# A change to a kernel

A Trainium2 kernel in Tile. Each change is traced through the code before it is run; then its result is given, and at the end why.

## The inputs

From the reference program:

~~~python
D_MODEL = 1024
BATCH = 1
SEQ = 512
DEPTH = 2
CHUNK = 64
N_A_LAYERS = max(1, DEPTH // 2)
N_B_LAYERS = DEPTH - N_A_LAYERS
A_HEADS = 16
A_HEAD_DIM = D_MODEL // A_HEADS
A_LEFT_CHUNKS = 8
A_BAND = (A_LEFT_CHUNKS + 1) * CHUNK
A_MAX_REL = 2 * CHUNK
B_HEADS = 16
B_NOPE_DIM = 64
B_ROPE_DIM = 32
B_V_DIM = 64
B_Q_LORA = 384
B_KV_LORA = 256
ROPE_THETA = 10000.0
Q_BLOCK = 128
FFN_DIM = 2816
CONV_WIDTH = 3
NORM_EPS = 1e-6
NEG_INF = -1e30
DEPTH_2 = 1
EPS = 1e-6
DA_HEADS = 8
DA_HEAD_DIM = 64
DA_WIDTH = DA_HEADS * 2 * DA_HEAD_DIM
ML_HEADS = 4
ML_WIDTH = D_MODEL
ML_HEAD_DIM = ML_WIDTH // ML_HEADS
CONV_WIDTH_2 = 4
D_FF = 2816
FFN_RES = 0.5
N_MOD = 9
_drawn_inputs = setup_inputs
def setup_inputs(seed=0):
    out = dict(first_inputs(seed))
    for name, value in second_inputs(seed + 1).items():
        if name != "x":
            out[name + "_2"] = value
    return out
def setup_inputs(seed=0):
    import zlib
    import numpy as np
    out = dict(_drawn_inputs(seed))
    spreads = {}
    factors = {'norm1_g': 8.0,
     'norm2_g': 5.805,
     'kv_mod_b': 8.0,
     'kv_norm_g': 8.0,
     'b_kv_lat_norm_g': 8.0,
     'b_q_norm_g': 8.0,
     'f_conv_b': 6.303,
     'final_g': 2.865,
     'lambda_q1_2': 45.939,
     'lambda_k1_2': 64.0,
     'lambda_q2_2': 14.592,
     'g_subln_2': 50.846,
     'conv_b_2': 8.0,
     'ml_skip_2': 95.714,
     'g_mlnorm_2': 79.021,
     'g_ff2_2': 11.09,
     'g_ff1_2': 5.992}
    for name, (base, spread) in spreads.items():
        noise = np.random.default_rng([zlib.crc32(name.encode()), seed]).standard_normal(out[name].shape)
        drawn = base * np.exp(spread * noise) if base else spread * noise
        out[name] = __import__('jax').numpy.asarray(drawn.astype(out[name].dtype))
    for name, factor in factors.items():
        out[name] = (out[name] * factor).astype(out[name].dtype)
    return out
~~~

## The kernel

This version passes the check below. Parts that the changes do not touch are left out, as marked.

~~~python
import math
from contextlib import ExitStack
import numpy as np
import concourse.bass as bass
import concourse.tile as tile
from concourse import mybir
from concourse.masks import make_identity
from concourse._compat import with_exitstack
F32 = mybir.dt.float32
F32R = mybir.dt.float32r
I32 = mybir.dt.int32
AF = mybir.ActivationFunctionType
ALU = mybir.AluOpType
PSUM = bass.MemoryType.PSUM
T = 512
P = 128
# ... lines 17 to 19 left out
KF = 22
# ... lines 21 to 27 left out
_COLS = [
    ("mod_b0", 48), ("norm1_g0", 8), ("mod_b1", 48), ("kv_mod_b", 16), ("b_ada", 72),
    ("norm1_g1", 8), ("norm2_g0", 8), ("norm2_g1", 8),
# ... lines 31 to 42 left out
def _blocks(w):
    k, n = w.shape
    return np.ascontiguousarray(
        w.reshape(k // P, P, n // P, P).transpose(2, 1, 0, 3).reshape(n // P, P, k)
    )
def _group(b, g):
    n, p, k = b.shape
    return np.ascontiguousarray(b.reshape(n // g, g, p, k).transpose(0, 2, 1, 3).reshape(n // g, p, g * k))
def _slab(w, cols, kts):
    k, n = w.shape
    a = w.reshape(k // P // kts, kts, P, n // cols, cols).transpose(3, 0, 2, 1, 4)
    return np.ascontiguousarray(a.reshape(n // cols, k // P // kts, P, kts * cols))
def _tail(w):
    return _group(_blocks(w[-TAIL * P:]), 4)
def _rows(w, k0, k1, g):
    return _group(_blocks(w[k0 * P:k1 * P]), g)
# ... lines 59 to 63 left out
def _consts():
# ... lines 65 to 73 left out
    dcos = np.cos(ang.astype(np.float64)).astype(np.float32).T[freq]
    dsin = np.sin(ang.astype(np.float64)).astype(np.float32).T[freq] * sign[:, None]
    ropec = np.ascontiguousarray(np.stack([dcos, dsin]))
    t = np.arange(T)
    first = (t % CH) == 0
    scanm = np.ascontiguousarray(np.stack([
# ... lines 80 to 96 left out
    return dict(ropec=ropec, scanm=scanm, slr=np.ascontiguousarray(np.stack([sl, sr])),
                pl=np.ascontiguousarray(pl.reshape(4, 7 * P)), tri=np.ascontiguousarray(tri)), invf, dcm
def layout(i):
    i = {k: np.asarray(v) for k, v in i.items()}
    o, invf, dcm = _consts()
    o["x"] = np.ascontiguousarray(i["x"][0].T.reshape(KD, P, T))
    o["c"] = np.ascontiguousarray(np.concatenate([i["c"], i["c_2"]], 0))
    o["pos"] = np.ascontiguousarray(i["positions"].reshape(1, T))
    o["mod"] = np.ascontiguousarray(np.concatenate(
        [w.T.reshape(-1, P, D) for w in (i["mod_w"][0], i["mod_w"][1], i["kv_mod_w"], i["w_ada_2"][0])], 0))
    vec = {
        "mod_b0": i["mod_b"][0], "mod_b1": i["mod_b"][1], "kv_mod_b": i["kv_mod_b"], "b_ada": i["b_ada_2"][0],
        "norm1_g0": i["norm1_g"][0], "norm1_g1": i["norm1_g"][1], "norm2_g0": i["norm2_g"][0],
        "norm2_g1": i["norm2_g"][1], "kv_norm_g": i["kv_norm_g"], "lat_g": i["b_kv_lat_norm_g"],
# ... lines 111 to 115 left out
        "b_if": np.concatenate([i["b_if_2"][0], np.zeros(P - 8, np.float32)]), "dcm": dcm.T.reshape(-1),
    }
    o["par"] = np.ascontiguousarray(
        np.concatenate([vec[n].reshape(w, P).T for n, w in _COLS], 1).astype(np.float32))
    wqkv = i["a_wqkv"][0]
    bq, bk = _blocks(wqkv[:, :1024]), _blocks(wqkv[:, 1024:2048])
    o["wqk"] = np.ascontiguousarray(np.stack([bq, bk], 1).reshape(16, P, D))
    o["wv"] = np.ascontiguousarray(wqkv[:, 2048:].reshape(KD, P, 1024))
    rel = np.clip(np.arange(P)[:, None] - (np.arange(T)[None, :] - 384), -128, 128) + 128
    o["bias"] = np.ascontiguousarray(i["a_rel_bias"][0][:, rel])
    o["wo"], o["wot"] = _rows(i["a_wo"][0], 0, 6, 1), _tail(i["a_wo"][0])
    for l in range(2):
        o[f"fin{l}"] = _blocks(i["f_win"][l])
        _down(o, f"fout{l}", i["f_wout"][l])
# ... lines 130 to 139 stand in the diff
        o[f"w{n}u"] = _blocks(i[f"w{n}_up_2"][0])
        _down(o, f"w{n}d", i[f"w{n}_down_2"][0])
    win = i["w_in_2"][0]
    perm = np.concatenate([np.r_[0:16, 32:48, 16:32, 48:64] + 64 * j for j in range(16)])
    dq, dk = _blocks(win[:, :1024][:, perm]), _blocks(win[:, 1024:2048][:, perm])
    o["dqk"] = np.ascontiguousarray(np.stack([dq, dk], 1).reshape(16, P, D))
    o["dv"] = _slab(win[:, 2048:3072], 256, 4)
    for j, n in enumerate(("wxm", "wop", "wga", "wgb")):
        o[n] = _blocks(win[:, 3072 + 1024 * j: 4096 + 1024 * j])
    for n in ("q", "k", "v"):
        w = i[f"w_m{n}_2"][0]
        o[f"wm{n}"] = np.ascontiguousarray(np.stack([_group(_blocks(w[h]), 2)[0] for h in range(4)]))
    wif = i["w_if_2"][0].reshape(3, 4, 2, P, 8).transpose(3, 0, 1, 2, 4)
    o["wif"] = np.ascontiguousarray(wif.reshape(P, 24, 8))
    o["wpa"] = _blocks(i["w_proj_a_2"][0])
    o["wpb"] = _blocks(i["w_proj_b_2"][0])
    o["wout"], o["woutt"] = _rows(i["w_out_2"][0], 0, 6, 1), _tail(i["w_out_2"][0])
    o["lam"] = np.ascontiguousarray(np.concatenate(
        [i[f"lambda_{n}_2"] for n in ("q1", "k1", "q2", "k2")], 0))
    return o
FULL = slice(0, T)
HALVES = (slice(0, T // 2), slice(T // 2, T))
class _Norm:
    def __init__(self, k, gs, sh):
        self.k, self.gs, self.sh = k, gs, sh
        self.accs = [k.tmp(tag="acc", bufs=3) for _ in range(2)]
        self.r, self.t = k.norm_tmps()
        self.u = [k.hl(k.gp, "u", 16) for _ in range(KD)]
    def stat(self, j, cs, fast=False):
# ... lines 169 to 188 left out
class _Norm2(_Norm):
    def __init__(self, k, g, gs, sh):
# ... lines 191 to 194 left out
        self.accs2 = [self.accs.pop(), k.tmp(tag="acc", bufs=3)]
        self.r1 = k.tmp(tag="rr", bufs=2)
# ... lines 197 to 205 left out
        ps = k.colsum([(a, k.epsones) for a in self.accs] + [(a, k.ones) for a in self.accs2], cs)
        k.rsqrt(self.r, ps, D, cs, self.t, eps=(k.eps2, EPS * EPS))
# ... lines 208 to 211 left out
        for cs in HALVES:
# ... lines 213 to 216 left out
class _NormOut(_Norm):
    def __init__(self, k, g):
        self.k, self.g = k, g
        self.accs = [k.tmp(tag="acc", bufs=3) for _ in range(2)]
# ... lines 221 to 227 left out
class _K:
# ... lines 229 to 232 left out
        self.gp = pool("gp")
        self.ps = pool("ps", space=PSUM)
# ... lines 235 to 238 left out
    def tmp(self, shape=(P, T), dt=F32, tag="tmp", bufs=6):
        return self.gp.tile(list(shape), dt, tag=tag, bufs=bufs, name=tag)
    def pg(self, n=T, tag="g"):
        return self.ps.tile([P, n], F32, tag=tag, bufs={"g": 3, "s": 2, "t": 2, "o": 1}[tag], name="ps_" + tag)
    def wload(self, ap, n=1024):
        nc = self.nc
        r = self.gp.tile([P, 1024], F32, tag="wr", bufs=4, name="wr")
        nc.sync.dma_start(r[:, :n], ap)
        h = self.gp.tile([P, 1024], F32R, tag="wh", bufs=3, name="wh")
        l = self.gp.tile([P, 1024], F32R, tag="wl", bufs=3, name="wl")
        nc.scalar.copy(h[:, :n], r[:, :n])
        nc.vector.tensor_tensor(l[:, :n], r[:, :n], h[:, :n].bitcast(F32), ALU.subtract)
        return h, l
    def mm3(self, ps, wh, wl, xh, xl, start, stop):
        mm = self.nc.tensor.matmul
        mm(ps, wh, xh, start=start, stop=False)
        mm(ps, wh, xl, start=False, stop=False)
        mm(ps, wl, xh, start=False, stop=stop)
    def gemm(self, w, acts, off=0, tag="g"):
        ps = self.pg(tag=tag)
        n = len(acts)
        for k, (xh, xl) in enumerate(acts):
            s = slice(off + k * P, off + k * P + P)
            self.mm3(ps, w[0][:, s], w[1][:, s], xh, xl, k == 0, k == n - 1)
        return ps
    def split(self, src, h, l):
        self.nc.scalar.copy(h, src)
        self.nc.vector.tensor_tensor(l, src, h.bitcast(F32), ALU.subtract)
    def hl(self, pool, tag, bufs, src=None):
        h = pool.tile([P, T], F32R, tag=tag, bufs=bufs, name=tag + "h")
        l = pool.tile([P, T], F32R, tag=tag, bufs=bufs, name=tag + "l")
        if src is not None:
            self.split(src, h, l)
        return h, l
    def run_bg(self, n):
        for _ in range(min(n, len(self.bg))):
            self.bg.pop(0)()
    def sq(self, acc, j, src, cs=FULL, scale=1.0, eng=None, first=False):
# ... lines 277 to 279 left out
        s = self.tmp(tag="sq", bufs=2)
        ins = nc.scalar.activation(s[:, cs], src[:, cs], AF.Square, scale=scale)
        (eng or nc.vector).tensor_tensor(acc[:, cs], acc[:, cs], s[:, cs], ALU.add)
        return ins
    def colsum(self, accs, cs=FULL, tag="s"):
        ps = self.pg(tag=tag)[:, :cs.stop - cs.start]
        for n, (acc, w) in enumerate(accs):
# ... lines 287 to 291 left out
    def rsqrt(self, r, ms, dim, cs, tmp, eps=None):
        nc = self.nc
        r, t = r[:, cs], tmp[:, cs]
# ... lines 295 to 298 left out
        nc.vector.scalar_tensor_tensor(t, ms, (eps[1] if eps else EPS) * dim, t, ALU.add, ALU.mult)
        nc.vector.scalar_tensor_tensor(r, t, 1.5, r, ALU.add, ALU.mult)
    def norm_tmps(self):
        return self.tmp(tag="rr", bufs=2), self.tmp(tag="nt", bufs=1)
    def norm_mod(self, src, r, gs, sh, h, l, cs=FULL, eng=None):
        nc = self.nc
        eng = eng or nc.vector
        t = self.tmp(tag="tn", bufs=2)[:, cs]
        nc.vector.scalar_tensor_tensor(t, src[:, cs], gs, r[:, cs], ALU.mult, ALU.mult)
        if sh is None:
            self.split(t, h[:, cs], l[:, cs])
        else:
            nc.scalar.activation(h[:, cs], t, AF.Identity, bias=sh)
            if eng is nc.gpsimd:
                nc.scalar.activation(t, t, AF.Identity, bias=sh)
                eng.tensor_tensor(l[:, cs], t, h[:, cs].bitcast(F32), ALU.subtract)
            else:
                eng.scalar_tensor_tensor(l[:, cs], t, sh, h[:, cs].bitcast(F32), ALU.add, ALU.subtract)
    def latent_norm(self, src, dim, g):
        acc = self.tmp(tag="acc", bufs=3)
        for j, t in enumerate(src):
            ins = self.sq(acc, j, t, first=j == 0)
            if j == 0:
                self.lnexp(ins)
        r, t = self.norm_tmps()
        self.rsqrt(r, self.colsum([(acc, self.ones)]), dim, FULL, t)
        out = []
        for j, t in enumerate(src):
            x = self.hl(self.gp, "u", 16)
# ... lines 328 to 340 stand in the diff
            for j in range(8):
                ps = self.pg(tag="gsgtgstg"[j])[:, :T // 2]
# ... lines 343 to 349 stand in the diff
            norm.apply(cs)
    def resid(self, j, ps, g, cs=FULL):
        self.nc.vector.scalar_tensor_tensor(self.h[j][:, cs], ps, g, self.h[j][:, cs], ALU.mult, ALU.add)
    def gemm_halves(self, ws, acts):
        pss = [self.pg() for _ in ws]
        for cs in HALVES:
            for w, ps in zip(ws, pss):
                for k, (xh, xl) in enumerate(acts):
                    s = slice(k * P, k * P + P)
                    self.mm3(ps[:, cs], w[0][:, s], w[1][:, s], xh[:, cs], xl[:, cs], k == 0, k == len(acts) - 1)
        return pss
    def gemv(self, j, cact, bias):
        nc = self.nc
        w = self.gp.tile([P, D], F32, tag="wr", bufs=4, name="wr")
        nc.sync.dma_start(w, self.a["mod"][j])
        nc.vector.tensor_tensor_reduce(w, w, cact, 1.0, 0.0, ALU.mult, ALU.add, accum_out=self.mods[:, j:j + 1])
        nc.vector.tensor_tensor(self.mods[:, j:j + 1], self.mods[:, j:j + 1], bias, ALU.add)
    def gain_scale(self, sc, g):
        nc = self.nc
        o = self.gp.tile([P, 8], F32, tag="gs", bufs=3, name="gs")
        nc.vector.scalar_tensor_tensor(o, sc, 1.0, g, ALU.add, ALU.mult)
        return o
    def softmax(self, pool, s, n, add, scale, pn):
# ... lines 373 to 375 left out
        nc.vector.tensor_tensor_reduce(p[:, :n], s[:, :n], add, -scale, BIG, ALU.add, ALU.min, accum_out=st[:, 0:1])
        nc.scalar.activation(p[:, :n], p[:, :n], AF.Exp, bias=st[:, 0:1], scale=-1.0, accum_out=st[:, 1:2])
        nc.vector.reciprocal(st[:, 2:3], st[:, 1:2])
        return p, st
    def head(self, pool, probs, v, m):
        nc = self.nc
        pth = pool.tile([P, 13, P], F32R, tag="pth", bufs=2, name="pth")
        ptl = pool.tile([P, 13, P], F32R, tag="ptl", bufs=2, name="ptl")
        for i in range(4):
            p = probs(i)
            t = self.pg(tag="t")
            for j in range(i + 1):
                nc.tensor.transpose(t[:, j * P:(j + 1) * P], p[:, j * P:(j + 1) * P], self.ident)
# ... lines 389 to 408 stand in the diff
        oo = []
        for p in range(8):
            if p < 7:
                t = self.tmp(tag="tn", bufs=2)
                self.nc.sync.dma_start(t, dram[p])
            else:
                t = self.o32
            oo.append(self.hl(self.gp, "u", 16, t))
        return oo
    def build(self):
        nc, a, gp = self.nc, self.a, self.gp
# ... lines 420 to 437 left out
        with self.tc.tile_pool(name="ca", bufs=1) as ca:
# ... lines 439 to 442 left out
            m0, m1 = (lambda j: self.mods[:, 8 * j:8 * j + 8]), (lambda j: self.mods[:, 48 + 8 * j:56 + 8 * j])
            mk, ada = (lambda j: self.mods[:, 96 + 8 * j:104 + 8 * j]), (lambda j: self.mods[:, 112 + 8 * j:120 + 8 * j])
            norm = self.block_a(cact, m0)
# ... lines 446 to 448 left out
            with self.tc.tile_pool(name="pr", bufs=1) as pr:
                self.rope_tables(pr)
                norm = self.conv_ffn(0, norm, m0(5), 4, lambda: self.norm_of("kv_norm_g", mk(1), mk(0)))
                cact = self.c_act(ca, 1)
                norm = self.mla(norm, m1)
            self.bg = self.gemv_jobs(cact, [(j, 112, "b_ada") for j in range(112, 184)])
            norm = self.conv_ffn(1, norm, m1(5), 4, lambda: _Norm2(
                self, self.col("final_g", 0, 8), self.gain_scale(ada(1), self.col("g_ff1", 0, 8)), ada(0)))
        norm = self.swiglu("1", norm, ada(2), lambda: self.norm_of("g_mix", ada(4), ada(3)))
        norm = self.mix(norm, ada)
        self.swiglu("2", norm, ada(8), lambda: _NormOut(self, self.col("g_final", 0, 8)))
    def c_act(self, ca, j):
        nc = self.nc
        row = self.gp.tile([P, 1024], F32, tag="wr", bufs=4, name="crow")[0:1]
# ... lines 463 to 465 left out
        for q in range(2):
            s = slice(q * 512, q * 512 + 512)
            ps = self.pg()
            nc.tensor.matmul(ps, self.ones[0:1, :], row[:, s], start=True, stop=True)
            nc.scalar.copy(c[:, s], ps)
# ... lines 471 to 473 left out
    def norm_of(self, g, sc, sh):
        return _Norm(self, self.gain_scale(sc, self.col(g, 0, 8)), sh)
    def dump(self, name, tiles):
        if self.dbg and name in self.dbg:
            for k, t in enumerate(tiles):
                self.nc.sync.dma_start(self.dbg[name][k], t)
    def block_a(self, cact, m0):
        nc, a, gp = self.nc, self.a, self.gp
        gs = gp.tile([P, 8], F32, tag="gs", bufs=3, name="gs")
        norm = _Norm(self, gs, m0(0))
        u = norm.u
        with self.tc.tile_pool(name="pa", bufs=1) as pa:
            v32 = pa.tile([P, 4, 1024], F32, tag="v32", name="v32")
            def modulation(k):
                for j in (8 + k, k):
                    self.gemv(j, cact, self.col("mod_b0", j))
                nc.vector.scalar_tensor_tensor(gs[:, k:k + 1], self.mods[:, 8 + k:9 + k], 1.0,
                                               self.col("norm1_g0", k), ALU.add, ALU.mult)
            for cs in HALVES:
# ... lines 493 to 497 left out
                if not cs.start:
                    modulation(0)
                    w = self.wload(a["wv"][0])
            nc.sync.dma_start(self.par[:, 56:], a["par"][:, 56:])
            banks = [self.pg(tag=c) for c in "gggsstto"]
            vps = [banks[2 * t:2 * t + 2] for t in range(4)]
            for k in range(KD):
                if k:
                    modulation(k)
                    w = self.wload(a["wv"][k])
                h, l = u[k]
                for q, cs in enumerate(HALVES):
                    norm.one(k, gs, cs)
                    for t in (2 * q, 2 * q + 1):
                        ts = slice(t * P, t * P + P)
                        for c in range(2):
                            ns = slice(c * 512, c * 512 + 512)
                            self.mm3(vps[t][c], h[:, ts], l[:, ts], w[0][:, ns], w[1][:, ns], k == 0, k == KD - 1)
            for t in range(4):
                for c in range(2):
                    cs = slice(c * 512, c * 512 + 512)
                    nc.scalar.copy(v32[:, t, cs], vps[t][c])
            self.bg = self.gemv_jobs(cact, [(j, 0, "mod_b0") for j in range(16, 40)])
            od = [self.dp.tile([P, T], F32, tag=f"oa{p}", name=f"oa{p}") for p in range(7)]
            def project(p):
                wq = self.wload(a["wqk"][2 * p])
                ps = self.gemm(wq, u)
                qh, ql = self.hl(pa, "q", 4)
                nc.scalar.activation(qh, ps, AF.Copy, scale=0.125)
                nc.vector.scalar_tensor_tensor(ql, ps, 0.125, qh.bitcast(F32), ALU.mult, ALU.subtract)
                wk = self.wload(a["wqk"][2 * p + 1])
                k = self.hl(pa, "k", 4, self.gemm(wk, u))
                return (qh, ql), k, self.vsplit(pa, v32[:, :, p * P:p * P + P])
            nxt = project(0)
            for p in range(8):
                (qh, ql), (kh, kl), v = nxt
                for e in range(2):
                    b = pa.tile([P, T], F32, tag="b", bufs=2, name="b")
                    nc.sync.dma_start(b, a["bias"][2 * p + e])
                    nc.gpsimd.memset(b[0:64, 448:512], NEG)
                    rs = slice(64 * e, 64 * e + 64)
                    def probs(i):
                        n = P * (i + 1)
                        s = self.pg(tag="s")
                        qs = slice(i * P, i * P + P)
                        self.mm3(s[:, :n], qh[rs, qs], ql[rs, qs], kh[rs, :n], kl[rs, :n], True, True)
                        pr, st = self.softmax(pa, s, n, b[:, 384 - P * i:512], 1.0, 4)
                        nc.vector.tensor_scalar(pr[:, :n], pr[:, :n], st[:, 2:3], None, ALU.mult)
                        return pr
                    self.pair_out(pa, od, p, self.head(pa, probs, [x[:, :, rs] for x in v], 64), e)
# ... lines 548 to 558 stand in the diff
            self.resid(j, self.gemm(x, oo[:6]), gate[:, j:j + 1])
        norm = mk_norm()
        self.tail(tw, oo[6:], gate, norm)
        return norm
    def conv_ffn(self, l, norm, gate, nbg, mk_norm):
        nc, a, gp = self.nc, self.a, self.gp
        u = norm.u
        cw = lambda tap, j: self.col(f"cw{l}", 44 * tap + j)
        def hidden(pf, f, hid):
            ws = [self.wload(a[f"fin{l}"][f + KF * half]) for half in range(2)]
            pss = self.gemm_halves(ws, u) if f == 0 else None
            y = []
            for half in range(2):
                j = f + KF * half
                ps = pss[half] if pss else self.gemm(ws[half], u)
                t = pf.tile([P, T], F32, tag="cv", bufs=6, name="cv")
                nc.scalar.activation(t, ps, AF.Identity, bias=self.col(f"cb{l}", j), scale=cw(2, j))
                nc.vector.scalar_tensor_tensor(t[:, 1:], ps[:, :T - 1], cw(1, j), t[:, 1:], ALU.mult, ALU.add)
                nc.vector.scalar_tensor_tensor(t[:, 2:], ps[:, :T - 2], cw(0, j), t[:, 2:], ALU.mult, ALU.add)
                y.append(t)
            nc.scalar.activation(y[0], y[0], AF.Silu)
            nc.vector.tensor_tensor(y[0], y[0], y[1], ALU.mult)
            hid.append(self.hl(pf, "hid", 24, y[0]))
            self.run_bg(nbg)
        norm = self.ffn(hidden, f"fout{l}", gate, mk_norm)
        self.dump(f"hf{l}", self.h)
        return norm
    def ffn(self, hidden, wd, gate, mk_norm):
        with self.tc.tile_pool(name="pf", bufs=1) as pf:
            for pi, (f0, f1) in enumerate(PARTS):
                hid = []
# ... lines 590 to 596 stand in the diff
                n, g = f1 - f0, 8 // (f1 - f0)
                for j in range(8):
                    if j % g == 0:
                        w = self.wload(self.a[f"{wd}{pi}"][j // g])
                    self.resid(j, self.gemm(w, hid, (j % g) * n * P), gate[:, j:j + 1])
            self.run_bg(1000)
# ... lines 603 to 609 stand in the diff
        t = pool.tile([P, T], F32, tag="rt", bufs=2, name="rt")
# ... lines 611 to 617 stand in the diff
        nc.gpsimd.memset(hpi, math.pi / 2)
        sgn = pr.tile([P, 1], F32, tag="sgn", name="sgn")
        nc.gpsimd.memset(sgn, 1.0)
        for g in range(4):
            nc.gpsimd.affine_select(sgn[32 * g:32 * g + 32], sgn[32 * g:32 * g + 32], pattern=[[0, 1]],
                                    compare_op=ALU.is_ge, fill=-1.0, base=-16, channel_multiplier=1)
        self.cos = pr.tile([P, T], F32, tag="cos", name="cos")
        self.sin = pr.tile([P, T], F32, tag="sin", name="sin")
        with self.tc.tile_pool(name="pq", bufs=1) as pool:
            pi32 = pool.tile([P, T], I32, tag="pos", name="pos")
            nc.sync.dma_start(pi32, a["pos"].to_broadcast([P, T]))
# ... lines 629 to 633 left out
            nc.vector.tensor_scalar(n, ang, 1.0 / (2 * math.pi), magic, ALU.mult, ALU.add)
            nc.vector.tensor_scalar(n, n, -magic, None, ALU.add)
# ... lines 636 to 638 left out
            for c in (c1, c2, c3):
                nc.vector.scalar_tensor_tensor(ang, n, -c, ang, ALU.mult, ALU.add)
            lim = float(np.nextafter(np.float32(math.pi), np.float32(0)))
            nc.vector.tensor_scalar(ang, ang, lim, -lim, ALU.min, ALU.max)
            nc.scalar.activation(n, ang, AF.Abs)
            nc.scalar.activation(self.cos, n, AF.Sin, bias=hpi, scale=-1.0)
            nc.scalar.activation(self.sin, ang, AF.Sin)
            nc.vector.tensor_scalar(self.sin, self.sin, sgn, None, ALU.mult)
    def mla(self, norm, m1):
        nc, a, gp = self.nc, self.a, self.gp
        with self.tc.tile_pool(name="pm", bufs=1) as pm:
            cos, sin = self.cos, self.sin
            u = norm.u
# ... lines 652 to 658 stand in the diff
            psk = self.gemm(w, u)
            gs1 = self.gain_scale(m1(1), self.col("norm1_g1", 0, 8))
# ... lines 661 to 721 stand in the diff
        nc, a, gp = self.nc, self.a, self.gp
        u = norm.u
        hg = gp.tile([P, 8], F32, tag="hg", bufs=2, name="hg")
        nc.vector.tensor_scalar(hg, gt, 0.5, None, ALU.mult)
        def hidden(pf, f, hid):
            if f == 1 and isinstance(norm, _Norm2):
                norm.finish()
            ws = [self.wload(a[f"w{n}{c}"][f]) for c in "gu"]
            pss = self.gemm_halves(ws, u) if f == 0 else [self.gemm(w, u) for w in ws]
            t = pf.tile([P, T], F32, tag="cv", bufs=4, name="cv")
            nc.scalar.activation(t, pss[0], AF.Silu)
            nc.vector.tensor_tensor(t, pss[1], t, ALU.mult)
            hid.append(self.hl(pf, "hid", 24, t))
        out = self.ffn(hidden, f"w{n}d", hg, mk_norm)
        self.dump(f"hs{n}", self.h)
        return out
    def mix(self, norm, ada):
        nc, a, gp = self.nc, self.a, self.gp
        u = norm.u
        with self.tc.tile_pool(name="px", bufs=1) as px:
# ... lines 742 to 748 stand in the diff
                    w = self.wload(a["wout"][j], 768)
                    self.resid(j, self.gemm(w, mm[:6]), gt[:, j:j + 1])
                norm = self.norm_of("g_ff2", ada(7), ada(6))
                self.tail(tw, mm[6:], gt, norm)
        self.dump("hx", self.h)
        return norm
    def mlstm(self, u, mg):
        nc, a, gp = self.nc, self.a, self.gp
        dram = {n: [self.dp.tile([P, T], F32, tag=f"{n}{j}", name=f"{n}{j}") for j in range(8)]
                for n in ("mv", "xc", "xs", "so", "sg", "y")}
        for n in ("mq", "mk"):
            dram[n] = [self.dp.tile([4, P, T], F32, tag=f"{n}{h}", name=f"{n}{h}") for h in range(4)]
        with self.tc.tile_pool(name="pl", bufs=1) as pl:
# ... lines 762 to 765 left out
            slr = [pl.tile([P, T], F32, tag="slr", bufs=2, name="slr") for _ in range(2)]
# ... lines 767 to 769 left out
            self.ml_prep(pl, u, dram, plc, slr, brow)
            self.ml_heads(pl, u, mg, dram, plc, tri, slr, brow)
    def ml_prep(self, pp, u, dram, plc, slr, b):
        nc, a = self.nc, self.a
        wr = self.gp.tile([P, 1024], F32, tag="wr", bufs=4, name="wif32")
# ... lines 775 to 779 left out
        nc.scalar.copy(wif, wif32)
        nc.vector.tensor_tensor(wif[:, :, 32:40], wif32[:, :, 32:40], wif[:, :, 0:8].bitcast(F32), ALU.subtract)
        big = lambda: pp.tile([P, T], F32, tag="stg", bufs=5, name="stg")
        gps = self.pg(tag="s")
        def conv(j):
            w = self.wload(a["wxm"][j])
            ps = self.gemm(w, u, tag="t")
            x = pp.tile([P, 4, T], F32R, tag="xs", bufs=4, name="xs")
            self.split(ps, x[:, 0], x[:, 1])
# ... lines 789 to 791 left out
            for d in range(1, 4):
                nc.vector.scalar_tensor_tensor(t[:, d:], ps[:, :T - d], cw(3 - d), t[:, d:], ALU.mult, ALU.add)
            nc.scalar.activation(t, t, AF.Silu)
            nc.sync.dma_start(dram["xc"][j], t)
            self.split(t, x[:, 2], x[:, 3])
            return [(x[:, q], x[:, q + 1]) for q in (0, 2)]
        def project(h, xs):
            for ni, n in enumerate("vqk"):
                w = self.wload(a[f"wm{n}"][h], 512)
                for e in range(2):
                    ps = self.gemm(w, [x[n != "v"] for x in xs], 256 * e)
                    if n == "v":
                        t = big()
                        nc.scalar.copy(t, ps)
                        nc.sync.dma_start(dram["mv"][2 * h + e], t)
                        x = self.hl(pp, "qk", 6, t)
                    else:
                        x = self.hl(pp, "qk", 6, ps)
                        for q in range(2):
                            nc.sync.dma_start(dram["m" + n][h][2 * q + e], x[q].bitcast(F32))
# ... lines 812 to 821 left out
        for j in range(8):
            if j == 4:
                spread()
            w = self.wload(a["wop"][j])
            t = big()
            nc.scalar.activation(t, self.gemm(w, u), AF.Sigmoid)
            nc.sync.dma_start(dram["so"][j], t)
            x = big()
            nc.sync.dma_start(x, dram["xc"][j])
            nc.vector.scalar_tensor_tensor(x, x, self.col("ml_skip", j), t, ALU.mult, ALU.mult)
            nc.sync.dma_start(dram["xs"][j], x)
    def ml_gates(self, pp, gps, plc, slr, b):
        nc, a = self.nc, self.a
        rows = [x[0:8, q] for x in [pp.tile([P, 4, T], F32, tag="xs", bufs=4, name="rows") for _ in range(2)]
# ... lines 836 to 838 left out
        nc.scalar.copy(gl, gps[32:40, :])
        gt = row("gt")
        nc.vector.scalar_tensor_tensor(gt, gps[0:8, :], self.col("b_if")[0:8], gl, ALU.add, ALU.add)
# ... lines 842 to 852 left out
        nc.vector.scalar_tensor_tensor(fg, fg, 0.0, e1, ALU.min, ALU.subtract)
        nc.vector.tensor_tensor_scan(b, sm0, fg, 0.0, ALU.mult, ALU.add)
        nc.vector.tensor_tensor(ig, ig, b, ALU.subtract)
        cm = row("cm")[0:4]
        nc.vector.tensor_tensor_scan(cm, sm1, ig, NEG, ALU.add, ALU.max)
# ... lines 858 to 862 left out
        nc.vector.tensor_tensor_scan(sml[:, 17:25], sml[:, 0:8], sml[:, 8:16], 0.0, ALU.max, ALU.add)
        c3 = lambda t: t.rearrange("p (c k) -> p c k", k=CH)
        nc.vector.tensor_tensor(c3(cm), c3(cm), sml[:, 16:24].unsqueeze(2).to_broadcast([4, 8, CH]), ALU.max)
        nc.vector.scalar_tensor_tensor(b, b, -1.0, cm, ALU.mult, ALU.subtract)
        nc.vector.tensor_scalar(cm, cm, -1.0, None, ALU.mult)
        def spread():
            psd = self.pg(tag="t")
# ... lines 870 to 883 left out
    def ml_heads(self, pl, u, mg, dram, plc, tri, slr, b):
        nc, a, gp = self.nc, self.a, self.gp
# ... lines 886 to 897 left out
        def scores(h):
            ksl, qsl = back4("mk", h), back4("mq", h)
            x = pl.tile([P, 4, T], F32R, tag="xs", bufs=4, name="sw").rearrange("p a t -> p (a t)")
            x2 = pl.tile([P, T], F32R, tag="qk", bufs=6, name="sw2")
# ... lines 902 to 904 left out
            for j in range(4):
# ... lines 906 to 913 left out
                nc.vector.tensor_tensor(ar[:, :P], ar[:, :P], tri, ALU.add)
# ... lines 915 to 917 left out
                self.split(wt[:, :n], *sw[j])
            return sw
        def values(h):
            v32 = [back("mv", 2 * h + e) for e in range(2)]
            vt = []
            for tp in range(2):
                ps = self.pg(tag="s")
                for t2 in range(2):
                    for e in range(2):
                        t = 2 * tp + t2
                        nc.tensor.transpose(ps[:, 256 * t2 + P * e:256 * t2 + P * e + P],
                                            v32[e][:, t * P:t * P + P], self.ident)
                vt.append(self.hl(pl, "qk", 6, ps))
            return vt
        def output(h, sw, vt):
            num = []
            for e in range(2):
                ps = self.pg()
                for j in range(4):
                    vs = slice(256 * (j % 2) + P * e, 256 * (j % 2) + P * e + P)
                    self.mm3(ps[:, P * j:], vt[j // 2][0][:, vs], vt[j // 2][1][:, vs], *sw[j], j == 0, j == 3)
                num.append(ps)
            den = self.pg(tag="o")
# ... lines 941 to 944 left out
        def normed(h, num, den):
            em = self.pg()
# ... lines 947 to 951 left out
            acc = self.tmp(tag="acc", bufs=3)
# ... lines 953 to 959 left out
            for e in range(2):
                j = 2 * h + e
                so, xs = back("so", j), back("xs", j)
                t = self.tmp(tag="tn", bufs=2)
                nc.vector.scalar_tensor_tensor(t, num[e], self.col("g_mlnorm", j), r, ALU.mult, ALU.mult)
                nc.vector.tensor_tensor(t, t, so, ALU.mult)
                nc.vector.tensor_tensor(t, t, xs, ALU.add)
                if h < 3:
                    nc.sync.dma_start(dram["y"][j], t)
                y.append(t)
            return y
        def gate(j):
            w = self.wload(a["wgb"][j])
            t = pl.tile([P, T], F32, tag="stg", bufs=5, name="sg")
            nc.scalar.copy(t, self.gemm(w, u))
            nc.sync.dma_start(dram["sg"][j], t)
        sw, vt = scores(0), values(0)
        for h in range(4):
            gate(2 * h)
            nxt = scores(h + 1) if h < 3 else None
            gate(2 * h + 1)
# ... lines 981 to 985 left out
        ybs = [self.hl(gp, "u", 16, back("y", j)) for j in range(6)] + [self.hl(gp, "u", 16, t) for t in y]
        for js in ((0, 1, 2), (3, 4, 5), (6, 7)):
            ws = [self.wload(a["wpb"][j]) for j in js]
            pss = [self.pg() for _ in js]
            for ks in ((0, 6), (6, 8)):
                for w, ps in zip(ws, pss):
                    for k in range(*ks):
                        s = slice(k * P, k * P + P)
                        self.mm3(ps, w[0][:, s], w[1][:, s], *ybs[k], k == 0, k == 7)
            for j, ps in zip(js, pss):
# ... lines 996 to 998 left out
                nc.vector.tensor_tensor(mg[j], mg[j], t, ALU.add)
    def diff(self, u, px):
        nc, a, gp = self.nc, self.a, self.gp
        ya = []
        y32 = [px.tile([P, T], F32, tag="mg", bufs=8, name="y") for _ in range(8)]
        with self.tc.tile_pool(name="pd", bufs=1) as pd:
            cos = pd.tile([P, T], F32, tag="cos", name="cos")
            sin = pd.tile([P, T], F32, tag="sin", name="sin")
            nc.sync.dma_start(cos, a["ropec"][0])
            nc.sync.dma_start(sin, a["ropec"][1])
            lv = pd.tile([P, 4, 64], F32, tag="lv", name="lv")
            for j in range(4):
                nc.sync.dma_start(lv[:, j], a["lam"][j:j + 1, :].to_broadcast([P, 64]))
            lc = pd.tile([P, 4], F32, tag="lc", name="lc")
            for j in range(2):
                nc.vector.tensor_tensor_reduce(lv[:, 2 * j], lv[:, 2 * j], lv[:, 2 * j + 1], 1.0, 0.0, ALU.mult,
                                               ALU.add, accum_out=lc[:, j:j + 1])
            nc.scalar.activation(lc[:, 0:2], lc[:, 0:2], AF.Exp)
            nc.vector.tensor_tensor(lc[:, 2:3], lc[:, 1:2], lc[:, 0:1], ALU.subtract)
            nc.vector.tensor_scalar(lc[:, 2:3], lc[:, 2:3], -0.2, None, ALU.add)
            gsub = pd.tile([P, 1], F32, tag="gsub", name="gsub")
            nc.vector.tensor_scalar(gsub, self.col("g_subln"), 0.8, None, ALU.mult)
            v32s = {}
            def project(hd):
                if hd % 2 == 0:
                    ws = [self.wload(a["dv"][hd // 2, kk]) for kk in range(2)]
                    v32 = v32s[hd // 2] = pd.tile([P, 4, 256], F32, tag="v32", bufs=1, name="v32")
                    for t in range(4):
                        ts = slice(t * P, t * P + P)
                        ps = self.pg()[:, :256]
                        for k in range(KD):
                            w, ks = ws[k // 4], slice((k % 4) * 256, (k % 4) * 256 + 256)
                            self.mm3(ps, u[k][0][:, ts], u[k][1][:, ts], w[0][:, ks], w[1][:, ks], k == 0, k == 7)
                        nc.scalar.copy(v32[:, t], ps)
                v = self.vsplit(pd, v32s[hd // 2][:, :, (hd % 2) * P:(hd % 2) * P + P])
# ... lines 1034 to 1042 stand in the diff
                (qh, ql), (kh, kl), v = nxt
                if hd < 7:
                    nxt = project(hd + 1)
                def probs(i):
                    n = P * (i + 1)
                    qs = slice(i * P, i * P + P)
                    pp = []
                    for c in range(2):
                        rs = slice(64 * c, 64 * c + 64)
                        s = self.pg(tag="s")
                        self.mm3(s[:, :n], qh[rs, qs], ql[rs, qs], kh[rs, :n], kl[rs, :n], True, True)
                        pp.append(self.softmax(pd, s, n, self.mask[:, 384 - P * i:512], 0.125, 4))
# ... lines 1055 to 1057 left out
                    nc.vector.scalar_tensor_tensor(p0[:, :n], p1[:, :n], s1[:, 3:4], p0[:, :n], ALU.mult, ALU.add)
                    return p0
                ops = self.head(pd, probs, v, P)
                nc.scalar.copy(y32[hd], ops)
                sq = pd.tile([P, T], F32, tag="hn", bufs=2, name="hs")
                nc.scalar.activation(sq, ops, AF.Square)
                r = pd.tile([P, T], F32, tag="hn", bufs=2, name="hr")
                self.rsqrt(r, self.colsum([(sq, self.ones)], tag="o"), 128, FULL, sq)
                nc.vector.scalar_tensor_tensor(y32[hd], y32[hd], gsub, r, ALU.mult, ALU.mult)
            ga = [self.gemm(self.wload(a["wga"][j]), u) for j in range(2)]
            slots = [("qk", 8)] * 6 + [("vs", 4)] * 4 + [("p", 4)] * 4 + [("rt", 2)] * 2
            yas = []
            for j, y in enumerate(y32):
                h, l = [pd.tile([P, T], F32R, tag=t, bufs=n, name="yh") for t, n in slots[2 * j:2 * j + 2]]
                self.split(y, h, l)
                yas.append((h, l))
            mg = []
            for j in range(8):
                t = pd.tile([P, T], F32, tag="hn", bufs=2, name="sg")
                nc.scalar.activation(t, ga.pop(0), AF.Sigmoid)
                m = px.tile([P, T], F32, tag="mg", bufs=8, name="mg")
                nc.vector.tensor_tensor(m, self.gemm(self.wload(a["wpa"][j]), yas), t, ALU.mult)
                mg.append(m)
                if j < 6:
                    ga.append(self.gemm(self.wload(a["wga"][j + 2]), u))
# ... lines 1083 to 1086 left out
def kernel(**inputs):
# ... lines 1088 to 1100 left out
    return np.ascontiguousarray(np.asarray(y).reshape(D, T).T).reshape(1, T, D)
~~~

## The check

Each version is built for the chip and then run in the instruction-level simulator with its race detector on. The run must end, and the outputs must be finite and agree with the reference within bounds. A version can fail by a data race, a semaphore race, a deadlock, NaN or inf, wrong values, a read of memory that it has not written, or a refusal by the build. The simulator fills memory that was never written with NaN and refuses most reads of bytes that still belong to an earlier tile. Tile gives a tile its slot at its first write; tiles of one tag take their slots in the order in which the code first writes them, while other ready work may be reordered; a deadlock over slots is found when the kernel is built.

## Change 1, to the kernel above

~~~diff
--- before.py
+++ after.py
@@ -130,10 +130,9 @@
     o["wdkv"] = _blocks(i["b_wdkv"])
     o["wkr"] = _blocks(np.tile(i["b_wkr"], (1, 4)))
     o["wdq"] = _blocks(i["b_wdq"][0])
-    o["wuk"] = _group(_blocks(i["b_wuk"]), 4)
-    o["wuv"] = _slab(i["b_wuv"], 512, 2)[:, 0]
-    o["wuq"] = _group(_blocks(i["b_wuq"][0]), 2)
-    o["wqr"] = _group(_blocks(i["b_wqr"][0]), 2)
+    o["wp"] = np.ascontiguousarray(np.concatenate(
+        [_blocks(i["b_wuk"]), _blocks(i["b_wuv"]), _blocks(i["b_wuq"][0])], 2))
+    o["wqr"] = _blocks(i["b_wqr"][0])
     o["bwo"], o["bwot"] = _rows(i["b_wo"][0], 0, 6, 1), _tail(i["b_wo"][0])
     for n in (1, 2):
         o[f"w{n}g"] = _blocks(i[f"w{n}_gate_2"][0])
@@ -328,13 +327,13 @@
             self.norm_mod(t, r, self.col(g, j), None, *x)
             out.append(x)
         return out
-    def tail_weights(self, pool, tag, wname):
+    def tail_weights(self, pool, tags, wname):
         nc = self.nc
-        w = pool.tile([P, 4, 1024], F32R, tag=tag, name="tw")
+        w = [pool.tile([P, 1024], F32R, tag=t, bufs=n, name="tw") for t, n in tags]
         for q in range(2):
             r = self.gp.tile([P, 1024], F32, tag="wr", bufs=4, name="wr")
             nc.sync.dma_start(r, self.a[wname][q])
-            self.split(r, w[:, q], w[:, 2 + q])
+            self.split(r, w[2 * q], w[2 * q + 1])
         return w
     def tail(self, tw, acts, gate, norm):
         for cs in HALVES:
@@ -343,7 +342,7 @@
                 q, off = j // 4, (j % 4) * TAIL * P
                 for k in range(TAIL):
                     s = slice(off + k * P, off + k * P + P)
-                    self.mm3(ps, tw[:, q, s], tw[:, 2 + q, s], acts[k][0][:, cs], acts[k][1][:, cs],
+                    self.mm3(ps, tw[2 * q][:, s], tw[2 * q + 1][:, s], acts[k][0][:, cs], acts[k][1][:, cs],
                              k == 0, k == TAIL - 1)
                 self.resid(j, ps, gate[:, j:j + 1], cs)
                 norm.stat(j, cs)
@@ -389,20 +388,42 @@
             sl = slice(i, 4 * i + 1, 3)
             self.split(t[:, :P * (i + 1)].rearrange("p (j q) -> p j q", q=P), pth[:, sl, :], ptl[:, sl, :])
         ps = self.pg(tag="o")
-        o = ps[:m, :]
         for j in range(4):
             f = lambda x: x[:, 4 * j:3 * j + 4, :].rearrange("p b q -> p (b q)")
-            self.mm3(o[:, j * P:], v[0][:, j], v[1][:, j], f(pth), f(ptl), j == 0, j == 3)
+            o = ps[:, j * P:]
+            if m == P:
+                self.mm3(o, v[0][:, j], v[1][:, j], f(pth), f(ptl), j == 0, j == 3)
+            elif len(v) == 2:
+                self.mm3(o[:m], v[0][:, j], v[1][:, j], f(pth), f(ptl), j == 0, j == 3)
+            else:
+                w = v[0][:, j]
+                both = [(o, w.rearrange("p a d -> p (a d)"), f(pth)), (o[:m], w[:, 0], f(ptl))]
+                for q, x in enumerate(both[::-1] if j == 3 else both):
+                    nc.tensor.matmul(*x, start=j == 0 and q == 0, stop=j == 3 and q == 1)
         return ps
+    def halves(self, ps, ts, both, low, q=None):
+        nc = self.nc
+        for e in range(2):
+            r, o = slice(64 * e, 64 * e + 64), slice(64 - 64 * e, 128 - 64 * e)
+            nc.scalar.copy(ts[e][r], ps[r])
+            if both:
+                nc.gpsimd.dma_start(ts[e][o], ts[e][r])
+            nc.vector.tensor_tensor(low[r] if both else ts[e][o], ps[r], ts[e][r].bitcast(F32), ALU.subtract)
     def vsplit(self, pool, src):
         h = pool.tile([P, 4, P], F32R, tag="vs", bufs=4, name="vsh")
         l = pool.tile([P, 4, P], F32R, tag="vs", bufs=4, name="vsl")
         self.split(src, h, l)
         return h, l
-    def pair_out(self, pool, dram, p, ps, e):
+    def pair_out(self, pool, dram, p, ps, e, lows=False):
         if e == 0:
             self.o32 = pool.tile([P, T], F32, tag="o", bufs=2, name="o")
-        self.nc.scalar.copy(self.o32[64 * e:64 * e + 64], ps[0:64, :])
+        o = self.o32[64 * e:64 * e + 64]
+        if lows:
+            t = self.tmp(tag="tn", bufs=2)[0:64]
+            self.nc.scalar.copy(t, ps[64:128, :])
+            self.nc.vector.tensor_tensor(o, ps[0:64, :], t, ALU.add)
+        else:
+            self.nc.scalar.copy(o, ps[0:64, :])
         if e == 1 and p < 7:
             self.nc.sync.dma_start(dram[p], self.o32)
     def pairs_back(self, dram):
@@ -548,11 +569,11 @@
                     if e == 0 and p < 7:
                         nxt = project(p + 1)
                 self.run_bg(3)
-            out = self.branch_out(pa, od, "wo", m0(2), lambda: self.norm_of("norm2_g0", m0(4), m0(3)))
+            out = self.branch_out(pa, [("pth", 2), ("ptl", 2)] * 2, od, "wo", m0(2), lambda: self.norm_of("norm2_g0", m0(4), m0(3)))
         self.dump("ha", self.h)
         return out
-    def branch_out(self, pool, od, w, gate, mk_norm):
-        tw = self.tail_weights(pool, "v32", w + "t")
+    def branch_out(self, pool, tags, od, w, gate, mk_norm):
+        tw = self.tail_weights(pool, tags, w + "t")
         oo = self.pairs_back(od)
         for j in range(8):
             x = self.wload(self.a[w][j], 768)
@@ -590,7 +611,7 @@
                 for f in range(f0, f1):
                     hidden(pf, f, hid)
                 if pi == 2:
-                    tw = self.tail_weights(pf, "tw", wd + "t")
+                    tw = self.tail_weights(pf, [("tw", 4)] * 4, wd + "t")
                     last = []
                     for f in range(f1, KF):
                         hidden(pf, f, last)
@@ -603,7 +624,7 @@
             norm = mk_norm()
             self.tail(tw, last, gate, norm)
         return norm
-    def rope(self, pool, ps, cos, sin, h, l):
+    def rope(self, pool, ps, cos, sin):
         nc = self.nc
         s = pool.tile([P, T], F32, tag="rt", bufs=2, name="rt")
         nc.vector.stream_shuffle(s, ps, [(j + 16) % 32 for j in range(32)])
@@ -611,7 +632,7 @@
         nc.vector.tensor_tensor(t, ps, cos, ALU.mult)
         nc.vector.tensor_tensor(s, s, sin, ALU.mult)
         nc.vector.tensor_tensor(t, t, s, ALU.add)
-        self.split(t, h, l)
+        return t
     def rope_tables(self, pr):
         nc, a = self.nc, self.a
         hpi = pr.tile([P, 1], F32, tag="hpi", name="hpi")
@@ -652,7 +673,7 @@
             ck32, cq32 = [], []
             ws = [self.wload(a["wdkv"][j]) for j in range(2)]
             for ps in self.gemm_halves(ws, u):
-                t = pm.tile([P, T], F32, tag="k", bufs=4, name="lat")
+                t = pm.tile([P, T], F32, tag="k", bufs=6, name="lat")
                 nc.scalar.copy(t, ps)
                 ck32.append(t)
             w = self.wload(a["wkr"][0])
@@ -661,61 +682,62 @@
             u1 = [self.hl(gp, "u", 16) for _ in range(KD)]
             for j in range(KD):
                 self.norm_mod(self.h[j], norm.r, gs1[:, j:j + 1], m1(0)[:, j:j + 1], *u1[j])
-            kr = self.hl(gp, "u", 16)
-            self.rope(pm, psk, cos, sin, *kr)
+            kr = gp.tile([P, T], F32R, tag="u", bufs=16, name="kr")
+            t = self.rope(pm, psk, cos, sin)
+            nc.scalar.copy(kr[0:96], t[0:96])
+            nc.vector.tensor_tensor(kr[64:96], t[64:96], kr[64:96].bitcast(F32), ALU.subtract)
             for j in range(3):
                 w = self.wload(a["wdq"][j])
                 t = pm.tile([P, T], F32, tag="q", bufs=4, name="lat")
                 nc.scalar.copy(t, self.gemm(w, u1))
                 cq32.append(t)
             ck = self.latent_norm(ck32, 256, "lat_g")
-            v32 = pm.tile([P, 4, 1024], F32, tag="v32", name="v32")
-            for c in range(2):
-                w = self.wload(a["wuv"][c])
-                for t in range(4):
-                    ts = slice(t * P, t * P + P)
-                    ps = self.pg()
-                    for k in range(2):
-                        ks = slice(k * 512, k * 512 + 512)
-                        self.mm3(ps, ck[k][0][:, ts], ck[k][1][:, ts], w[0][:, ks], w[1][:, ks], k == 0, k == 1)
-                    cs = slice(c * 512, c * 512 + 512)
-                    nc.scalar.copy(v32[:, t, cs], ps)
             cq = self.latent_norm(cq32, 384, "q_norm_g")
             scale = (64 + 32) ** -0.5
             od = [self.dp.tile([P, T], F32, tag=f"ob{p}", name=f"ob{p}") for p in range(7)]
-            ws, qrs = {}, {}
+            qrs = {}
             def project(p):
-                if p % 4 == 0:
-                    ws["uk"] = self.wload(a["wuk"][p // 4])
-                    ws["qr"] = self.wload(a["wqr"][p // 4], 768)
+                w = self.wload(a["wp"][p], 896)
+                kn = [pm.tile([P, T], F32R, tag="k", bufs=6, name="kn") for _ in range(3)]
+                self.halves(self.gemm(w, ck), kn, True, kn[2])
+                qn = [pm.tile([P, T], F32R, tag="q", bufs=4, name="qn") for _ in range(2)]
+                self.halves(self.gemm(w, cq, 512), qn, False, None)
                 if p % 2 == 0:
-                    ws["uq"] = self.wload(a["wuq"][p // 2], 768)
-                kn = self.hl(pm, "k", 4, self.gemm(ws["uk"], ck, 256 * (p % 4)))
-                qn = self.hl(pm, "q", 4, self.gemm(ws["uq"], cq, 384 * (p % 2)))
-                if p % 2 == 0:
-                    qrs[p // 2] = self.hl(gp, "u", 16)
-                    self.rope(pm, self.gemm(ws["qr"], cq, 384 * ((p // 2) % 2)), cos, sin, *qrs[p // 2])
-                return kn, qn, qrs[p // 2], self.vsplit(pm, v32[:, :, p * P:p * P + P])
+                    h, l = self.hl(gp, "u", 16, self.rope(pm, self.gemm(self.wload(a["wqr"][p // 2], 384), cq), cos, sin))
+                    for g in range(4):
+                        qrs[g] = pm.tile([P, T], F32R, tag="qr", bufs=6, name="qr")
+                        for q, x in enumerate((h, l, h)):
+                            nc.gpsimd.dma_start(qrs[g][32 * q:32 * q + 32], x[32 * g:32 * g + 32])
+                ps = self.pg()
+                for t in range(4):
+                    ts = slice(t * P, t * P + P)
+                    for k in range(2):
+                        s = slice(256 + k * P, 384 + k * P)
+                        self.mm3(ps[:, ts], ck[k][0][:, ts], ck[k][1][:, ts], w[0][:, s], w[1][:, s], k == 0, k == 1)
+                v = pm.tile([P, 4, 2, 2, 64], F32R, tag="vs", bufs=2, name="vs")
+                ps = ps.rearrange("p (j e d) -> p j e d", j=4, e=2)
+                nc.scalar.copy(v[:, :, :, 0], ps)
+                nc.vector.tensor_tensor(v[:, :, :, 1], ps, v[:, :, :, 0].bitcast(F32), ALU.subtract)
+                return kn, qn, [qrs[2 * (p % 2) + e] for e in range(2)], v
             nxt = project(0)
             for p in range(8):
                 kn, qn, qr, v = nxt
                 for e in range(2):
                     rs = slice(64 * e, 64 * e + 64)
-                    g = (2 * p + e) % 4
-                    rr = slice(32 * g, 32 * g + 32)
                     def probs(i):
                         n = P * (i + 1)
-                        s = self.pg(tag="s")
+                        s = self.pg(tag="s")[:, :n]
                         qs = slice(i * P, i * P + P)
-                        self.mm3(s[:, :n], qn[0][rs, qs], qn[1][rs, qs], kn[0][rs, :n], kn[1][rs, :n], True, False)
-                        self.mm3(s[:, :n], qr[0][rr, qs], qr[1][rr, qs], kr[0][rr, :n], kr[1][rr, :n], False, True)
+                        nc.tensor.matmul(s, qn[e][:, qs], kn[e][:, :n], start=True, stop=False)
+                        nc.tensor.matmul(s, qn[e][rs, qs], kn[2][rs, :n], start=False, stop=False)
+                        nc.tensor.matmul(s, qr[e][0:96, qs], kr[0:96, :n], start=False, stop=True)
                         pr, st = self.softmax(pm, s, n, self.mask[:, 384 - P * i:512], scale, 4)
                         nc.vector.tensor_scalar(pr[:, :n], pr[:, :n], st[:, 2:3], None, ALU.mult)
                         return pr
-                    self.pair_out(pm, od, p, self.head(pm, probs, [x[:, :, rs] for x in v], 64), e)
+                    self.pair_out(pm, od, p, self.head(pm, probs, [v[:, :, e]], 64), e, True)
                     if e == 0 and p < 7:
                         nxt = project(p + 1)
-            out = self.branch_out(pm, od, "bwo", m1(2), lambda: self.norm_of("norm2_g1", m1(4), m1(3)))
+            out = self.branch_out(pm, [("pth", 2), ("ptl", 2)] * 2, od, "bwo", m1(2), lambda: self.norm_of("norm2_g1", m1(4), m1(3)))
         self.dump("hm", self.h)
         return out
     def swiglu(self, n, norm, gt, mk_norm):
@@ -742,7 +764,7 @@
             mg = self.diff(u, px)
             self.mlstm(u, mg)
             with self.tc.tile_pool(name="pt", bufs=1) as pt:
-                tw = self.tail_weights(pt, "tw", "woutt")
+                tw = self.tail_weights(pt, [("tw", 4)] * 4, "woutt")
                 mm = [self.hl(gp, "u", 16, mg[k]) for k in range(8)]
                 gt = ada(5)
                 for j in range(8):
@@ -1034,9 +1056,7 @@
                 qk = []
                 for q in range(2):
                     w = self.wload(a["dqk"][2 * hd + q])
-                    x = self.hl(pd, "qk", 8)
-                    self.rope(pd, self.gemm(w, u), cos, sin, *x)
-                    qk.append(x)
+                    qk.append(self.hl(pd, "qk", 8, self.rope(pd, self.gemm(w, u), cos, sin)))
                 return (*qk, v)
             nxt = project(0)
             for hd in range(8):
~~~

### Trace

1. The hunks, in order.
 - `layout`: `wuk`, `wuv`, `wuq` become one `wp` of 256+256+384 = 896 columns per block; `wqr` is ungrouped.
 - `tail_weights`/`tail`: one `[P,4,1024]` tile becomes four `[P,1024]` tiles on given tags.
 - `head`: three PV forms, PSUM tag `o`.
 - `halves` (new): copies, SBUF-to-SBUF DMAs, subtracts.
 - `pair_out`: `lows` adds PSUM rows 64-127.
 - `branch_out`, `ffn`, `mix`: tag lists passed.
 - `rope`: returns `t`; callers split.
 - `mla`: tags `k` 6, `q` 4, `qr` 6, `vs` 2; packed `kr`; new score matmuls.
 - `diff`: uses the returned `t`.

2. Layout of `wp`. `_blocks(w)` gives `(n/P, P, k)`. `b_wuk` is 256 by 1024: (8,128,256); `b_wuv` the same; `b_wuq[0]` 384 by 1024: (8,128,384). Concatenation on axis 2 gives (8,128,896). Offsets are 0, 256, 512. `gemm(w, ck)` uses 0-255, `gemm(w, cq, 512)` uses 512-895, and the V slices are `256+k*P` to `384+k*P`. `wqr` is 384 by 512: (4,128,384), indexed `p // 2` from 0 to 3. The former group of two at offset `384*((p//2)%2)` names the same blocks. Whether left-out lines of `kernel` list inputs by name cannot be seen; the dictionary passes through `layout`.

3. V product. Per block, `w[:, s]` is [128 of k, 128 columns of head pair p], moving operand; `ck` time slice is stationary. The output is [time, 128] at `ps[:, ts]`. For each t a group starts and stops before the next opens, so `start` clearing the bank's bits does not harm finished columns. Columns split as `(j e d)` with 4, 2, 64: j time tile, e head, d. `v[:, :, e]` is `[P,4,2,64]`: high then low. Agrees with the former `v32[:, :, p*P...]`.

4. `head` with `v=[v[:, :, e]]`, m=64. `len(v)` is 1, so the else branch. `w = v[0][:, j]` is [P,2,64], rearranged to 128 contiguous columns. The first matmul writes 128 rows: rows 0-63 get vh·ph, rows 64-127 vl·ph. The second adds vh·pl to rows 0-63. Block a `m == 64` and tuple of two takes `o[:m]`. Is `o[:m]` the same region as before? Yes, `ps[:m, j*P:]`.

5. Start flags there. j=0: `both` with q=0 start on 128 rows, clearing all four quadrants, and the second accumulates. j=1,2: widths 384, 256; `f(pth)` selects `x[:, 4j:3j+4]`, 4-j blocks. j=3: reversed; the small matmul first, then the 128-row one with `stop=True` at q=1, covering all rows. Every column's bits were set at j=0 in all quadrants. Argument order `(out, lhsT, rhs)` matches `matmul(*x)`. Rows 64-127 closed by the last stop. That closes accumulation.

6. `pair_out` with `lows`. `scalar.copy(t, ps[64:128])` writes `t` on partitions 0-63 from PSUM 64-127: a start-partition shift, 64 rows. The older code already writes `o32[64:128]` from `ps[0:64]`, the same shift in the other direction. Then `tensor_tensor(o, ps[0:64], t, add)` has one PSUM input and one SBUF input, within the Trainium skill's limit of one PSUM tensor; out starts at 0 or 64. The inputs t and ps both start in partition 0. Numerically it sums vh·ph+vh·pl and vl·ph. Fine. Tag `tn` bufs 2 is F32 [P,T], same shape as elsewhere.

7. `halves` for kn: `ts` has kn[0], kn[1], kn[2]. e=0: r=0:64, o=64:128. `copy(ts[0][0:64], ps[0:64])`; a DMA copies it to `ts[0][64:128]`; `low[0:64] = ps - high`. e=1: r=64:128, o=slice(0,64); the DMA fills `ts[1][0:64]`; `low[64:128]`. So kn[0] is head-0 high twice, kn[1] head-1 high twice, kn[2] both lows. The subtract's SBUF input and PSUM input start on the same partitions. DMA is F32R to F32R, no cast; one 64-partition source and destination of one tile, disjoint.

8. `halves` for qn: `both` False. qn[e][r] high; `ts[e][o] = ps[r] - high`, written at the other half: input start 0, output start 64, or reverse, 64 rows. Score `qn[e][:, qs]` with `kn[e][:, :n]`, K=128: qh·kh + ql·kh. Then `qn[e][rs]` with `kn[2][rs]`: qh·kl. All three terms are present; for e=1, rs=64:128 holds qn[1] high and kn[2] low of head 1. Right.

9. Rotary part. `kr[0:96]` gets rope high copies; `wkr` tiled four times, so rows 0-31, 32-63, 64-95 are equal. Then `kr[64:96] = t - high`. So kr is kh, kh, kl. qrs[g]: for q,x in (h,l,h): rows 0-31 h, 32-63 l, 64-95 h. Product: qh·kh + ql·kh + qh·kl. Matmul reads rows 0:96 only, so rows 96-127 of qr and kr are never read. Is the copy to 0:96 legal in partition span? Start 0, count 96; the read of `kr[64:96]` in place is elementwise same address, input and output equal, both inputs start at 64. Float32r subtract output is written rounded as elsewhere in `split`.

10. Head to g. Before, g=(2p+e)%4; now `qrs[2*(p%2)+e]`: p=0: 0,1; p=1: 2,3; p=2: 0,1. Even p refills the dict. `project(p+1)` runs during e=0 of p after `head`; the closure `probs` reads `qr` unpacked from `nxt` before, so a list of tiles, not the dict. For e=1 of p=1, qr[1] is old tile 3 while project(2) writes four new.

11. Slots, the main risk. `qr` bufs 6. project(0) takes 1-4 (g0..g3). At p=1, e=0, project(2) writes four more: slots 5, 6, then 7 and 8 must reuse g0 and g1 of the first set. Those are last read at p=0 e=1, earlier. Live at that time: g3 for p=1 e=1, and g2 done. OK: six suffices. p=3: project(4) needs four; the previous set's g0,g1 read at p=2, done; free plus fine. No cycle.
 `k` bufs 6: the lats take 2 first; kn sets of 3. project(0): slots 3-5. project(1), issued in p=0 after e=0: needs 3; slot 6 and the lat slots, released once `latent_norm` read them. project(2) during p=1 e=0: needs project(0)'s three, last read p=0 e=1, earlier. No cycle. `q` bufs 4: lats 3, qn sets of 2: project(0) uses slot 4 and lat 1; project(1) lat 2, 3. project(2) reuses project(0). Fine.
 `vs` bufs 2: v of p and of p+1. Fine. Its size is 4·2·2·64=1024 elements, 4 KiB.

12. `u` tag, 16 slots. norm.u uses 16, u1 takes 16 in turn after `psk`. kr is now one tile, taking a slot of u1[0]. Order: the writes to kr come before the `wdq` gemms that read all u1! u1 is 16 tiles, all filling 16 slots; kr is the 17th, and needs u1[0] released, whose last read is `gemm(w, u1)` for j=2, later in code. Formerly `kr = hl(gp,"u",16)` stood in the same place with `rope` writing it before the wdq loop. Is it a cycle? The copy waits for release of u1[0], which comes from PE matmuls in the wdq gemms; those need `wload` with `nc.scalar.copy(h…)`. Other ready work may be reordered, so scalar copies for the weights may go ahead of kr's copy; tile writes within one tag stay ordered. The `psk` PSUM, tag `g` of 3, is released by `rope` reads into `t`, tag `rt`, not by kr. So the gemms proceed with three banks. The subtract waits too. No cycle.

13. Later u tiles: kr 1, ck 4, cq 6 gives 11, then `qrs` h,l 2 per even p: 13; next 15; then 17 and 19. The later ones reuse the first pairs, or u1 slots: with oldest freed. Live long: kr, ck, cq = 11, plus 2 at a time, read by DMAs. Five free. `pairs_back` needs 16 at the end: kr and ck are then free after last scores.

14. Stale bytes under `tail_weights` tags in attention: `pth`, `ptl` bufs 2 each are `[P,13,P]`, 1664 columns; the `[P,1024]` tile fits the slot max. Order pth, ptl, pth, ptl gives four tiles; w[0], w[1] split q=0, w[2], w[3] q=1. `tail` reads `tw[2*q]`, `tw[2*q+1]`. The former layout was `w[:, q]`, `w[:, 2+q]`; consistent. In the ffn and mix, tag `tw` bufs 4, 16 KiB as before.

15. Space and held weights. In `mla` the 16 KiB `v32` goes; `k` adds 4 KiB and `qr` 12 KiB; `vs` stays 8 KiB. The net is zero. `w` lives across `project` while `wqr` loads: two of three `wh`/`wl` slots, so the next weight can load.

16. The DMAs. `nc.gpsimd.dma_start` moves F32R to F32R. Step 7 called it no cast; the Trainium skill's DMA page says a float32r destination always casts, which only the GpSimd queue may do, and that is the queue used. The value is already rounded, so the copy keeps it. Each destination's partitions are written once, and the matmul on `qn`/`kn` depends on tile accesses that Tile tracks. The DMA reads `ts[e][r]` after the ScalarE copy through the same tracking.

17. Row groups. The score group mixes K=128, K=64 at 0 or 64, and K=96 at 0 into one `s` bank. The skill warns about different row tiles writing one bank at once. The first uses all rows and so overlaps the second; the third covers rows 0-95, which overlaps 64-127 (e=1) or 0-63 (e=0). No pair is disjoint, so they cannot run side by side. Flags: True/False, False/False, False/True, over the same `s[:, :n]`.

18. `rope` callers. `diff` evaluates `rope` first, then `hl` splits `t`; `rt` tiles of two tags (`s`, `t`) are read by `split` before reuse in the next call. In `project` the same. `qr`'s three 32-row DMAs read `x[32g:32g+32]` of h and l: written by `split`.

19. Forecast. The riskiest new access is the 128-row read of `kn[e]`, half filled by DMA; the loop `for e in range(2)` with `both` True fills both halves. Next is the 17th `u` tile, `kr`, closed because `t` frees `psk` before it. No printed line leaves a fault, so a pass is expected, with remaining doubt over partition-shifted writes and builder checks.

Verdict before the run: it passes the check (chance of passing: 83 in 100).

### Result

The version passed the check.

## Why change 1 passed

A near version deadlocked:

~~~text
DeadlockException: Deadlock detected!
Tile wh_6556 (needed by I-6558, InstTensorCopy from kernel.py::249) is waiting for a slot of tag 'wh' (without tag= or offset=, a tile's tag is its name) of pool 'gp' (bufs=3); all of that tag's slots are held by wh_6538, wh_6544, wh_6550.
Tile wr_7429 (needed by I-7430, InstDMACopy from kernel.py::246) is waiting for a slot of tag 'wr' (without tag= or offset=, a tile's tag is its name) of pool 'gp' (bufs=4); all of that tag's slots are held by wr_6554, wr_6947, wr_7417, wr_7423.
If the tiles on a line above must be live at the same time, raise bufs= for their tag or give some of them another tag.
[cut]
~~~

From that version to this one (the hunks that bear on the fault; one other is left out):

~~~diff
--- before.py
+++ after.py
@@ -131,8 +131,7 @@
     o["wkr"] = _blocks(np.tile(i["b_wkr"], (1, 4)))
     o["wdq"] = _blocks(i["b_wdq"][0])
-    o["wuk"] = _group(_blocks(i["b_wuk"]), 4)
-    o["wuv"] = _group(_blocks(i["b_wuv"]), 4)
-    o["wuq"] = _group(_blocks(i["b_wuq"][0]), 2)
-    o["wqr"] = _group(_blocks(i["b_wqr"][0]), 2)
+    o["wp"] = np.ascontiguousarray(np.concatenate(
+        [_blocks(i["b_wuk"]), _blocks(i["b_wuv"]), _blocks(i["b_wuq"][0])], 2))
+    o["wqr"] = _blocks(i["b_wqr"][0])
     o["bwo"], o["bwot"] = _rows(i["b_wo"][0], 0, 6, 1), _tail(i["b_wo"][0])
     for n in (1, 2):
@@ -696,18 +696,13 @@
             scale = (64 + 32) ** -0.5
             od = [self.dp.tile([P, T], F32, tag=f"ob{p}", name=f"ob{p}") for p in range(7)]
-            ws, qrs = {}, {}
+            qrs = {}
             def project(p):
-                if p % 4 == 0:
-                    ws["uk"] = self.wload(a["wuk"][p // 4])
-                    ws["qr"] = self.wload(a["wqr"][p // 4], 768)
-                    ws["uv"] = self.wload(a["wuv"][p // 4])
+                w = self.wload(a["wp"][p], 896)
+                kn = [pm.tile([P, T], F32R, tag="k", bufs=6, name="kn") for _ in range(3)]
+                self.halves(self.gemm(w, ck), kn, True, kn[2])
+                qn = [pm.tile([P, T], F32R, tag="q", bufs=4, name="qn") for _ in range(2)]
+                self.halves(self.gemm(w, cq, 512), qn, False, None)
                 if p % 2 == 0:
-                    ws["uq"] = self.wload(a["wuq"][p // 2], 768)
-                kn = [pm.tile([P, T], F32R, tag="k", bufs=6, name="kn") for _ in range(3)]
-                self.halves(self.gemm(ws["uk"], ck, 256 * (p % 4)), kn, True, kn[2])
-                qn = [pm.tile([P, T], F32R, tag="q", bufs=4, name="qn") for _ in range(2)]
-                self.halves(self.gemm(ws["uq"], cq, 384 * (p % 2)), qn, False, None)
-                if p % 2 == 0:
-                    h, l = self.hl(gp, "u", 16, self.rope(pm, self.gemm(ws["qr"], cq, 384 * ((p // 2) % 2)), cos, sin))
+                    h, l = self.hl(gp, "u", 16, self.rope(pm, self.gemm(self.wload(a["wqr"][p // 2], 384), cq), cos, sin))
                     for g in range(4):
                         qrs[g] = pm.tile([P, T], F32R, tag="qr", bufs=6, name="qr")
@@ -718,7 +713,6 @@
                     ts = slice(t * P, t * P + P)
                     for k in range(2):
-                        s = slice(256 * (p % 4) + k * P, 256 * (p % 4) + k * P + P)
-                        self.mm3(ps[:, ts], ck[k][0][:, ts], ck[k][1][:, ts], ws["uv"][0][:, s], ws["uv"][1][:, s],
-                                 k == 0, k == 1)
+                        s = slice(256 + k * P, 384 + k * P)
+                        self.mm3(ps[:, ts], ck[k][0][:, ts], ck[k][1][:, ts], w[0][:, s], w[1][:, s], k == 0, k == 1)
                 v = pm.tile([P, 4, 2, 2, 64], F32R, tag="vs", bufs=2, name="vs")
                 ps = ps.rearrange("p (j e d) -> p j e d", j=4, e=2)
~~~

The easiest break was the three-slot `wh`/`wl` ring of `wload`. In the near version `project(0)` loaded `ws["uk"]`, `ws["qr"]` and `ws["uv"]` and kept them for later `p`; `ws["uq"]` then needed a fourth slot. All three have readers after that load, `uk` and `uv` up to `project(3)` and `qr` up to `project(2)`. Those readers write PSUM tiles of tag `g`, which are first written in code order, behind the gemm that needs `uq`. Further, `project(2)`'s `kn` tiles need slots released by scores that need `qn` from `uq`. So the cycle closes.

The message fits: `wh_6556` waits while `wh_6538`, `wh_6544`, `wh_6550` hold all 3 slots, likely `uk`, `qr`, `uv` with `uq` waiting. `wr_6554`, likely `uq`'s raw tile, also stays held, so the `wr` line looks like a consequence.

Here `w = self.wload(a["wp"][p], 896)` carries all three weights, 256 + 256 + 384 columns, and is last read by the V matmuls of the same `project(p)`. Only `wqr` joins it on even `p`: two live of three. The kernel before the change held `uk`, `qr` and `uq`, exactly three, because its V weights had been used up before `project`.

The rule, that a tile waits until a slot of its tag is released, comes from the message and the code.

The trace in hindsight. Step 15 decided it: "two of three `wh`/`wl` slots" recounts correctly, though step 19 ranks `kn[e]` and `kr` as riskier and does not name the ring.

Step 7, "no cast", is false: the Trainium skill's DMA page counts a float32r destination as a cast, allowed from GpSimd; step 16 corrects it.

Step 18, "`rt` tiles of two tags (`s`, `t`)", is false: both carry the one tag `rt`, bufs 2; and `split` reads only `t`, while `s` is read by the add.

Step 9's equal row groups lean on table lines left out; step 2's input names on left-out `kernel` lines.

The pass settles, for the checker, the 17th `u` tile, the partition-shifted writes and the builder checks; a chip was not run.

To carry over. When a change adds or merges weights loaded through a shared ring, count the tiles of that tag live until their last reader, including those kept in a dictionary across calls, against `bufs`. Check whether those last readers wait on the next load.
